# A change to a kernel

A Trainium2 kernel in Tile for eight cores. Each change is traced through the code before it is run; then its result is given, and at the end why.

## The inputs

From the reference program:

~~~python
D_MODEL = 1024
BATCH = 1
SEQ = 512
DEPTH = 2
HEAD_DIM = 64
GRID_W = 64
RMS_EPS = 1e-6
NEG = -1e30
A_PATTERNS = ((128, 1), (512, 4), (2048, 16))
A_GROUPS = 3
A_HEADS = 4
A_W = A_GROUPS * A_HEADS * HEAD_DIM
A_OUT = A_HEADS * HEAD_DIM
B_HEADS = 8
B_W = B_HEADS * HEAD_DIM
B_WIN_ROWS = 8
B_WIN_COLS = 16
B_QCOLS = 16
B_KCOLS = 32
C_Q_HEADS = 8
C_KV_HEADS = 2
C_QW = C_Q_HEADS * HEAD_DIM
C_KVW = C_KV_HEADS * HEAD_DIM
C_QBLOCK = 128
ROPE_THETA = 10000.0
ROPE_AXIS_DIM = HEAD_DIM // 2
T5_BUCKETS = 32
T5_MAX_DIST = 1024
N_BRANCH = 3
GATE_W = N_BRANCH * D_MODEL
IN_SIZES = (A_W, A_W, A_W, B_W, B_W, B_W, C_QW, C_KVW, C_KVW, GATE_W)
IN_W = sum(IN_SIZES)
D_FF = math.ceil(8 * D_MODEL / 3 / 256) * 256
kernel_name = "hybrid_dilated_natten_gqa_gated_encoder"
_drawn_inputs = setup_float32
def setup_float32(seed: int = 0) -> dict:
    key = jax.random.key(0)
    ks = jax.random.split(key, 14)
    f32 = jnp.float32
    nrm = lambda k, shape, s: jax.random.normal(k, shape, f32) * s
    return {
        "x": nrm(ks[0], (BATCH, SEQ, D_MODEL), 1.0),
        "rel_bias_table": nrm(ks[1], (T5_BUCKETS, A_GROUPS * A_HEADS), 0.3),
        "norm1": 1.0 + nrm(ks[2], (DEPTH, D_MODEL), 0.05),
        "w_in": nrm(ks[3], (DEPTH, D_MODEL, IN_W), D_MODEL ** -0.5),
        "qk_gain": 1.0 + nrm(ks[4], (DEPTH, 6, HEAD_DIM), 0.05),
        "nat_rpb": nrm(ks[5], (DEPTH, B_HEADS, 2 * B_WIN_ROWS - 1, 2 * B_WIN_COLS - 1), 0.3),
        "w_br_a": nrm(ks[6], (DEPTH, A_OUT, D_MODEL), A_OUT ** -0.5),
        "w_br_b": nrm(ks[7], (DEPTH, B_W, D_MODEL), B_W ** -0.5),
        "w_br_c": nrm(ks[8], (DEPTH, C_QW, D_MODEL), C_QW ** -0.5),
        "w_o": nrm(ks[9], (DEPTH, D_MODEL, D_MODEL), D_MODEL ** -0.5),
        "norm2": 1.0 + nrm(ks[10], (DEPTH, D_MODEL), 0.05),
        "w_up": nrm(ks[11], (DEPTH, D_MODEL, 2 * D_FF), D_MODEL ** -0.5),
        "w_down": nrm(ks[12], (DEPTH, D_FF, D_MODEL), D_FF ** -0.5),
    }
def setup_float32(seed=0):
    import zlib
    import numpy as np
    out = dict(_drawn_inputs(seed))
    spreads = {}
    factors = {'norm1': 3.735, 'qk_gain': 4.637}
    for name, (base, spread) in spreads.items():
        noise = np.random.default_rng([zlib.crc32(name.encode()), seed]).standard_normal(out[name].shape)
        drawn = base * np.exp(spread * noise) if base else spread * noise
        out[name] = __import__('jax').numpy.asarray(drawn.astype(out[name].dtype))
    for name, factor in factors.items():
        out[name] = (out[name] * factor).astype(out[name].dtype)
    return out
def setup_inputs():
    return {k: jnp.asarray(v).astype(jnp.bfloat16) for k, v in setup_float32(0).items()}
~~~

## The kernel

This version passes the check below. Parts that the changes do not touch are left out, as marked.

~~~python
import math
import ml_dtypes
import numpy as np
import concourse.bass as bass
from concourse import mybir
BF = mybir.dt.bfloat16
F16 = mybir.dt.float16
F32 = mybir.dt.float32
I32 = mybir.dt.int32
AF = mybir.ActivationFunctionType
ALU = mybir.AluOpType
AX = mybir.AxisListType
# ... lines 13 to 15 left out
S, D, L = 512, 1024, 2
# ... lines 17 to 48 left out
def _bmask():
    m = np.zeros((128, 4, 48), np.float32)
    for x in range(128):
        q = 127 - x
        u, a = q // 64, q % 8
        for h in range(2):
            for m2 in range(2):
                qc = 32 * m2 + 4 * a + 2 * h + u
                c0 = min(max(qc - 8, 0), 48)
                for w in range(48):
                    kc = 16 * m2 + w
                    m[x, 2 * h + m2, w] = 0.0 if c0 <= kc < c0 + 16 else NEG
# ... lines 61 to 79 left out
def kernel(tc, ins, outs):
# ... lines 81 to 109 left out
    def after(a, b, dep=nosync):
        tc.add_manual_dep(a.ins, b.ins.name, dep, reason="order")
    with tc.sbuf_pool(name="cst", bufs=1) as cst, \
            tc.sbuf_pool(name="wts", bufs=1) as wts, \
            tc.sbuf_pool(name="gat", bufs=1) as gat, \
            tc.sbuf_pool(name="wk", bufs=1) as wk, \
            tc.sbuf_pool(name="rot", bufs=2) as rp, \
# ... lines 117 to 129 left out
        def st_tile():
            return pst.tile([128, S], F32, name="st")
# ... lines 132 to 147 left out
        identf = load_const(c_identf, [128, 128], F32, "identf", nc.scalar)
# ... lines 149 to 155 left out
        def load_wq(l, wq, blocks):
            for i in blocks:
                nc.sync.dma_start(out=wq[:, :, 64 * i:64 * i + 64], in_=wq_src[l][:, :, bass.ds(WQ_OFF[i], 64)])
# ... lines 159 to 193 left out
        W = {}
# ... lines 195 to 197 left out
        wq0 = wts.tile([128, 8, 960], BF, name="wq")
        W["wq"] = wq0
# ... lines 200 to 238 left out
        gnof = cst.tile([128, 2, L], F32, name="gnof")
        gC = cst.tile([128, L], F32, name="gC")
        xres0 = wk.tile([128, S], F32, name="xres0")
        def prep_gains(last_evac):
            t = nc.vector.tensor_copy(qkf[:], qkg[:])
            after(t, last_evac)
            nc.vector.tensor_scalar(qkf[:, :, 0::2], qkf[:, :, 0::2], 0.125, None, op0=ALU.mult)
            nc.vector.tensor_tensor(qkf[:, :, 2:3], qkf[:, :, 2:3], qkf[:, :, 3:4], ALU.mult)
            nc.vector.tensor_copy(gC[0:64], qkf[0:64, :, 4])
            nc.vector.tensor_copy(gC[64:128], qkf[64:128, :, 5])
        def prep_bias_A():
            for i in range(3):
                pf = st_tile()
# ... lines 252 to 260 left out
            for l in range(L):
                for h in range(2):
                    for m2 in range(2):
                        w0 = 18 - 2 * h - 16 * m2
                        nc.gpsimd.tensor_tensor(
                            bB[:, l, 2 * h + m2], tB[:, l, w0:w0 + 48],
                            bmask[:, 2 * h + m2, :].unsqueeze(2).broadcast_to([128, 48, 8]), ALU.add)
        def prep_residual():
# ... lines 269 to 272 left out
            nc.vector.tensor_copy(gnof[:], gno[:])
        ones_b = cst.tile([128, 128], BF, name="ones_b")
        nc.vector.memset(ones_b[:], 1.0)
        ones_f = cst.tile([128, 128], F32, name="ones_f")
        nc.vector.memset(ones_f[:], 1.0)
        mhalf = cst.tile([128, 4], F32, name="mhalf")
        nc.vector.memset(mhalf[:], -0.5)
        gnf = cst.tile([128, 8], F32, name="gnf")
        nc.vector.tensor_copy(gnf[:], gn[:])
        xg0 = gat.tile([128, 8, S], F16, name="xg")
        ms = wk.tile([128, 4], F32, name="ms")
        sqj = carve(1024)
        for k in range(8):
            pt = (pst if k % 2 else pss).tile([128, S], BF, name="st" if k % 2 else "s")
            for j in range(4):
                nc.tensor.transpose(pt[:, 128 * j:128 * j + 128], xt[:, j, 128 * k:128 * k + 128], ident[:])
            if k % 2:
                act_evac = nc.scalar.activation(xg0[:, k, :], pt[:], AF.Copy, scale=gnf[:, k:k + 1])
            else:
                last_evac = nc.vector.tensor_scalar(xg0[:, k, :], pt[:], gnf[:, k:k + 1], None, op0=ALU.mult)
        pl = nc.scalar.preload_act_table_set("natural_log_exp_and_others")
        for j in range(4):
# ... lines 295 to 310 stand in the diff
        v12 = wk.tile([128, 2, 2, 128], F16, name="v12")
        for t in (vC, v0, vB, v12):
            nc.gpsimd.memset(t[:], 1.0)
        def half(ap, h):
            return ap[:, 256 * h:256 * h + 256]
        class Rstd:
            def __init__(self, ms_ap, rb, h):
                self.rb, self.h = rb, h
                self.m = rp.tile([128, 2], F32, name="rs_m")
                nc.vector.tensor_scalar(self.m[:], ms_ap, 1.0 / D, EPS, op0=ALU.mult, op1=ALU.add)
                self.y = rp.tile([128, 2], F32, name="rs_y")
# ... lines 322 to 328 stand in the diff
                nc.scalar.copy(half(self.rb, self.h), pb[:, 0:256])
        def ss_total(ssG, h):
            mst = rp.tile([128, 2], F32, name="mst")
            nc.vector.tensor_reduce(mst[:], ssG[:, :, 2 * h:2 * h + 2].rearrange("p r j -> p j r"), axis=AX.X, op=ALU.add)
            return mst[:]
        def natpar(ap):
            return ap.rearrange("p (s q i) -> p q s i", s=2, q=2)
        def proj(p, wq, xg, i, h):
            for k in range(8):
                t = nc.tensor.matmul(half(p, h), lhsT=wq[:, k, 128 * i:128 * i + 128], rhs=half(xg[:, k, :], h),
                                     start=k == 0, stop=k == 7)
            return t
        def layer_head(wq, xg, pending):
            ps = [mm_tile() for _ in range(3)]
            proj(ps[0], wq, xg, 0, 0)
            if pending:
                pending()
            proj(ps[1], wq, xg, 1, 0)
            t = proj(ps[2], wq, xg, 2, 0)
            return ps, t
        def layer(l, head, xg, Rs, rb, xres, W, last, G):
            wq = W["wq"]
            pC, pB, pA = head
            proj(pC, wq, xg, 0, 1)
            rs = [Rs[0](), None]
            rs[0].spread()
            proj(pB, wq, xg, 1, 1)
            rs[1] = Rs[1]()
            epsD = r1.tile([128, 4, 128], BF, name="epsD")
            for u in range(4):
                nc.vector.tensor_scalar(epsD[:, u, :], ident[:], rs[u // 2].m[:, u % 2:u % 2 + 1], EPS, op0=ALU.mult, op1=ALU.mult)
            epsf = epsD[:].rearrange("p j t -> p (j t)")
            def square(ps):
# ... lines 362 to 368 stand in the diff
                    for h in range(2):
                        nc.tensor.matmul(pn[:, 256 * h:256 * h + 256], lhsT=ones_b[:],
                                         rhs=natpar(epsf)[:, bass.ds(par, 1), :, :],
# ... lines 372 to 380 stand in the diff
                nc.vector.scalar_tensor_tensor(
                    out=dst, in0=ps, scalar=qkf[lo:lo + 64, l, gi:gi + 1], in1=r, op0=ALU.mult, op1=ALU.mult)
            sqC = square(pC[:])
            pg = r1.tile([128, S], F16, name="pg")
            nc.scalar.activation(pg[:], pC[:], AF.Copy, scale=gC[:, l:l + 1])
# ... lines 386 to 392 stand in the diff
            nc.vector.tensor_tensor(t1[:], prot[:], sinT[:], ALU.mult)
            nc.vector.tensor_tensor(t1[:], t1[:], t2[:], ALU.add)
            nc.vector.tensor_tensor(qaC[0:64, :], t1[0:64, :], r[0:64, :], ALU.mult)
            nc.vector.tensor_tensor(kaC[0:64, :], t1[64:128, :], r[64:128, :], ALU.mult)
            rs[1].spread()
            if l == 0:
                prep_bias_A()
# ... lines 400 to 436 stand in the diff
                      r[64:128, :].rearrange("p (u i) -> p u i", u=4), 1, 1)
            def transpose_v():
                pv = pst.tile([128, S], F16, name="st")
                for j in range(4):
                    nc.tensor.transpose(pv[:, 128 * j:128 * j + 128], vt[:, 128 * j:128 * j + 128], identh[:])
                pvv = pv[:].rearrange("p (j e d) -> p e j d", j=4, e=2)
                nc.vector.tensor_copy(vB[:, :, 0:64], pvv[:, 1])
                nc.scalar.copy(v0[:, :, 0:64], pvv[:, 0])
            def norm_A12():
                r = norm_factor(square(pA12[:]), True)
                for g in range(2):
                    lo = 64 * g
                    apply(qaA[0:64, 1 + g, :], pA12[lo:lo + 64, 0:256], r[lo:lo + 64, 0:256], g, 0)
                    apply(kaA12[0:64, g, :], pA12[lo:lo + 64, 256:512], r[lo:lo + 64, 256:512], g, 1)
            def proj_v12():
                p = mm_tile()
                for s in range(2):
                    for k in range(8):
                        nc.tensor.matmul(p[:, 128 * s:128 * s + 128], lhsT=xg[:, k, bass.ds((2 * s + par) * 128, 128)],
                                         rhs=wq[:, k, 832:960], start=k == 0, stop=k == 7)
                for s in range(2):
                    nc.vector.tensor_scalar(v12[:, s, :, 0:64],
                                            p[:, 128 * s:128 * s + 128].rearrange("p (a d) -> p a d", a=2),
                                            rs[s].y[:, bass.ds(par, 1)], None, op0=ALU.mult)
            def prep_next():
# ... lines 462 to 470 stand in the diff
                if key not in outs_:
                    outs_[key] = mm_tile()
                return outs_[key]
            def recip(po, cols):
                rd = rp.tile([64, 256], F32, name="rd")
                nc.scalar.activation(rd[:, 0:cols], po[64:128, 0:cols], AF.Ln)
                lastact.append(nc.scalar.activation(rd[:, 0:cols], rd[:, 0:cols], AF.Exp, scale=-1.0))
                return rd
            def put_row(nm, st, dst):
                nc.tensor.matmul(st[64:65, 0:128], lhsT=nm[:], rhs=identh[:], start=True, stop=True)
                src = st[64:65, 0:128]
                if len(dst.shape) == 3:
                    src = src.unsqueeze(1).broadcast_to([1, 3, 128])
                nc.vector.tensor_copy(dst, src)
            class TileC:
                def __init__(self, u):
# ... lines 487 to 493 stand in the diff
                    self.st = st_tile()
                    put_row(self.nm, self.st, qaC[64:65, self.qs])
                def ST(self):
                    for j in range(4):
                        nc.tensor.matmul(self.st[:, 128 * j:128 * j + 128], lhsT=kaC[:, 128 * j:128 * j + 128],
                                         rhs=qaC[:, self.qs], start=True, stop=True)
                    self.e = rp.tile([128, S], F16, name="e")
                    nc.scalar.activation(self.e[:], self.st[:], AF.Exp)
                def PV(self):
                    h, uu = self.u // 2, self.u % 2
                    po = out_tile(("C", h))
                    for j in range(4):
                        nc.tensor.matmul(po[:, 128 * uu:128 * uu + 128], lhsT=vC[:, j, :], rhs=self.e[:, 128 * j:128 * j + 128],
                                         start=j == 0, stop=j == 3)
                    if uu:
                        rd = recip(po, 256)
                        pay = rp.tile([64, 256], F16, name="payC")
                        nc.vector.tensor_tensor(pay[:], po[0:64, 0:256], rd[:], ALU.mult)
                        G["send"](("C", h), half_of(oC, h), pay[:], "R (p j) f -> S (R p) j f", {"j": 4})
            class TileB:
                def __init__(self, h, m2):
                    self.h, self.m2 = h, m2
                    self.q0 = 256 * h + 128 * m2
                    self.b = bB[:, l, 2 * h + m2]
                    self.parts = [(1, 0, 8), (0, 0, 6), (2, 6, 8)] if m2 == 0 else [(2, 0, 8), (3, 2, 8), (1, 0, 2)]
                def S(self):
# ... lines 520 to 527 stand in the diff
                    self.st = st_tile()
                    put_row(self.nm, self.st, qaB[64:65, self.q0:self.q0 + 128])
                def ST(self):
                    o = 0
                    self.cols = []
                    av = anti[:].rearrange("p (q a) -> p q a", a=8)
                    qv = qaB[:, self.q0:self.q0 + 128].rearrange("p (q a) -> p q a", a=8)
                    for j, a0, a1 in self.parts:
                        n = 16 * (a1 - a0)
                        wj = 16 * (j - self.m2)
                        dst = self.st[:, o:o + n]
                        nc.tensor.matmul(dst, lhsT=self.b[:, wj:wj + 16, :].rearrange("p w r -> p (w r)"),
                                         rhs=av[:, :, a0:a1], start=True, stop=False)
                        nc.tensor.matmul(dst, lhsT=kaB[:, 128 * j:128 * j + 128], rhs=qv[:, :, a0:a1],
                                         start=False, stop=True)
                        self.cols.append((j, a0, a1, o, n))
                        o += n
                    self.e = rp.tile([128, S], F16, name="e")
                    nc.scalar.activation(self.e[:, 0:o], self.st[:, 0:o], AF.Exp)
                def PV(self):
                    po = out_tile(("B", self.h))
                    pov = po[:, 128 * self.m2:128 * self.m2 + 128].rearrange("p (q a) -> p q a", a=8)
                    for i, (j, a0, a1, o, n) in enumerate(self.cols):
                        nc.tensor.matmul(pov[:, :, a0:a1], lhsT=vB[:, j, :], rhs=self.e[:, o:o + n],
                                         start=i == 0, stop=i == 2)
                    if self.m2:
                        rd = recip(po, 256)
                        pay = rp.tile([64, 256], F16, name="payB")
                        pv_ = pay[:].rearrange("p (q m a) -> p q m a", m=2, a=8)
                        for m in range(2):
                            sl = slice(128 * m, 128 * m + 128)
                            nc.vector.tensor_tensor(pv_[:, :, m, :], po[0:64, sl].rearrange("p (q a) -> p q a", a=8),
                                                    rd[:, sl].rearrange("p (q a) -> p q a", a=8), ALU.mult)
                        G["send"](("B", self.h), half_of(oB, self.h), pay[:], "R (p j) f -> S (R p) j f", {"j": 4})
            class TileA:
                i0 = [0, 16, 48, 64]
                def __init__(self, s):
                    self.s, self.qs = s, slice(128 * s, 128 * s + 128)
                def S(self):
# ... lines 567 to 576 stand in the diff
                    nc.vector.tensor_reduce(m2[:, 1:2], s1[:, 0:256], axis=AX.X, op=ALU.max)
                    self.nm = rp.tile([128, 1], F16, name="nm")
                    nc.vector.tensor_reduce(self.nm[:], m2[:], axis=AX.X, op=ALU.max, negate=True)
                def row(self):
                    self.st = st_tile()
                    put_row(self.nm, self.st, qaA[64:65, :, self.qs])
                def ST(self):
                    s, qs, st, i0 = self.s, self.qs, self.st, self.i0
                    for kt in range(4):
                        o = 64 * kt
                        nc.tensor.matmul(st[:, o:o + 64], lhsT=ba0[:, s, 128 * kt:128 * kt + 128], rhs=anti[:, i0[kt]:i0[kt] + 64],
                                         start=True, stop=False)
                        nc.tensor.matmul(st[:, o:o + 64], lhsT=kaA0[:, 128 * kt:128 * kt + 128],
                                         rhs=qaA[:, 0, 128 * s + i0[kt]:128 * s + i0[kt] + 64], start=False, stop=True)
                    for g in range(2):
                        o = 256 + 128 * g
                        nc.tensor.matmul(st[:, o:o + 128], lhsT=ba12[:, g, :], rhs=anti[:], start=True, stop=False)
                        nc.tensor.matmul(st[:, o:o + 128], lhsT=kaA12[:, g, qs], rhs=qaA[:, 1 + g, qs], start=False, stop=True)
                    self.e = rp.tile([128, S], F16, name="e")
                    nc.scalar.activation(self.e[:], st[:], AF.Exp)
                def PV(self):
                    s, i0, e = self.s, self.i0, self.e
                    po = out_tile(("A", s))
                    for g in range(2):
                        o = 256 + 128 * g
                        nc.tensor.matmul(po[:, 0:128], lhsT=v12[:, s, g, :], rhs=e[:, o:o + 128], start=g == 0, stop=False)
                    for kt in range(4):
                        o = 64 * kt
                        nc.tensor.matmul(po[:, i0[kt]:i0[kt] + 64], lhsT=v0[:, kt, :], rhs=e[:, o:o + 64],
                                         start=False, stop=kt == 3)
                    rd = recip(po, 128)
                    pay = rp.tile([64, 128], F16, name="payA")
                    nc.vector.tensor_tensor(pay[:], po[0:64, 0:128], rd[:, 0:128], ALU.mult)
                    G["send"](("A", s), G["oA"][:, :, s, :], pay[:], "R p f -> S p R f", None)
            oC, oB, oA = G["oC"], G["oB"], G["oA"]
            def half_of(t, h):
                return t[:, :, 256 * h:256 * h + 256]
            sig = {}
            def gate_pieces(h):
                sg = r1.tile([128, 3, 256], F16, name=f"sig{h}")
                sig[h] = sg
                st_ = {}
                def sigmoid(p, b0, nb):
                    z = rp.tile([128, 2, 256], F32, name="z")
# ... lines 621 to 627 stand in the diff
                def piece(b, kk):
                    def f():
                        key = "bc" if b else "a"
                        if key not in st_:
                            st_[key] = mm_tile()
                        p = half(st_[key], max(b - 1, 0))
                        for k in range(4 * kk, 4 * kk + 4):
                            nc.tensor.matmul(p, lhsT=W["wg"][:, k, b, :], rhs=half(xg[:, k, :], h), start=k == 0, stop=k == 7)
                        if b == 1 and kk == 1:
                            sigmoid(st_["bc"], 1, 2)
                        if b == 0 and kk == 1:
                            sigmoid(st_["a"], 0, 1)
                    return f
                return [piece(b, kk) for b in (2, 1, 0) for kk in range(2)]
            mrg = {}
            def br_BC(h):
                G["wait"](("C", h), half_of(oC, h))
                p = mm_tile()
                for j in range(4):
                    nc.tensor.matmul(half(p, 1), lhsT=W["wC"][:, j, :], rhs=half(oC[:, j, :], h), start=j == 0, stop=j == 3)
                G["wait"](("B", h), half_of(oB, h))
                for j in range(4):
                    nc.tensor.matmul(half(p, 0), lhsT=W["wB"][:, j, :], rhs=half(oB[:, j, :], h), start=j == 0, stop=j == 3)
                t = rp.tile([128, 2, 256], F16, name="mac")
                nc.vector.tensor_tensor(t[:], p[:].rearrange("p (b t) -> p b t", b=2), sig[h][:, 1:3, :], ALU.mult)
                m_ = rp.tile([128, 256], F16, name="macs")
                nc.vector.tensor_tensor(m_[:], t[:, 0, :], t[:, 1, :], ALU.add)
                mrg[h] = m_
            def br_A(h):
                G["wait"](("A", h), oA[:, :, h, :])
                p = mm_tile()
                for p_ in range(2):
                    for hd in range(4):
                        nc.tensor.matmul(p[:, 128 * p_:128 * p_ + 128], lhsT=W["wa"][:, hd, :], rhs=oA[:, 2 * hd + p_, h, :],
                                         start=hd == 0, stop=hd == 3)
                ma = rp.tile([128, 256], F16, name="ma")
                nc.vector.tensor_tensor(ma[:], p[:, 0:256], sig[h][:, 0, :], ALU.mult)
                m_ = rp.tile([128, 256], F16, name="mrg")
                nc.vector.tensor_tensor(m_[:], ma[:], mrg[h][:], ALU.add)
                G["send"](("M", h), half_of(G["mG"], h), m_[:], "R (p j) f -> S (R p) j f", {"j": 8})
            x1 = wk.tile([128, S], F32, name="x1")
            def send_x(key, h, p, gain, prev_g, prev, xnew, xdst, ssdst):
                hs = slice(256 * h, 256 * h + 256)
                xb = rp.tile([128, 256], F16, name="xb")
                nc.vector.scalar_tensor_tensor(out=xb[:], in0=p, scalar=gain, in1=prev_g[:, hs], op0=ALU.mult, op1=ALU.add)
                G["send"]((key, h), xdst[:, :, hs], xb[:], "R p f -> S p R f", None)
                nc.vector.tensor_tensor(xnew[:, hs], p, prev[:, hs], ALU.add)
                sq = rp.tile([128, 256], BF, name="xsq")
                nc.scalar.activation(sq[:], xnew[:, hs], AF.Square)
                def finish_ss():
                    pq = st_tile()
                    for j in range(2):
                        nc.tensor.matmul(pq[:, j:j + 1], lhsT=sq[:, 128 * j:128 * j + 128], rhs=ones_b[:, 0:1], start=True, stop=True)
                    ss = rp.tile([128, 2], F32, name="ss")
                    nc.vector.tensor_copy(ss[:], pq[:, 0:2])
                    G["send"]((key + "s", h), ssdst[:, :, 2 * h:2 * h + 2], ss[:], "R p f -> S p R f", None)
                return finish_ss
            xg2, ssG, mG = G["xg2"], G["ssG"], G["mG"]
            def w_out(h):
                G["wait"](("M", h), half_of(mG, h))
                p = mm_tile()
# ... lines 689 to 710 stand in the diff
                    tiles[i - 1].row()
                if i < 10:
                    tiles[i].S()
                for f in fill[i]:
                    f()
                if 1 <= i <= 10:
# ... lines 717 to 726 stand in the diff
            rb2 = wk.tile([128, S], F32, name="rb2")
            aG = G["aG"]
            pl = nc.scalar.preload_act_table_set("silu_and_others")
            for t in lastact[-4:]:
                after(pl, t)
            lasts = [None]
            def up_mm(h, c, mid=None):
                fn = (128, 128, 96)[c]
                hs = slice(256 * h, 256 * h + 256)
                if c == 0:
                    G["wait"](("X", h), xg2[:, :, hs])
                p = mm_tile()
                for i in range(2):
                    for k in range(8):
                        nc.tensor.matmul(half(p[0:fn], i), lhsT=W["wu"][:, k, i, 128 * c:128 * c + fn], rhs=xg2[:, k, hs],
                                         start=k == 0, stop=k == 7)
                    if mid and i == 0:
                        mid()
                return p
            def up_rstd(h):
                G["wait"](("Xs", h), ssG[:, :, 2 * h:2 * h + 2])
                return Rstd(ss_total(ssG, h), rb2, h).spread
            def up_act(h, c, p):
                fn = (128, 128, 96)[c]
                hs = slice(256 * h, 256 * h + 256)
                sa = rp.tile([128, 256], F32, name="sa")
                nc.vector.tensor_tensor(sa[0:fn], half(p[0:fn], 0), rb2[0:fn, hs], ALU.mult)
                sg = rp.tile([128, 256], F16, name="sg")
                lasts[0] = nc.scalar.activation(sg[0:fn], sa[0:fn], AF.Silu)
                after(lasts[0], pl)
                sb = rp.tile([128, 256], F16, name="sb")
                nc.vector.tensor_tensor(sb[0:fn], half(p[0:fn], 1), rb2[0:fn, hs], ALU.mult)
                act = rp.tile([128, 256], F16, name="act")
                nc.vector.tensor_tensor(act[0:fn], sg[0:fn], sb[0:fn], ALU.mult)
                jn = fn // 16
                G["send"](("U%d" % c, h), aG[:, 8 * c:8 * c + jn, hs], act[0:fn], "R (p j) f -> S (R p) j f", {"j": jn})
            def wait_act(h):
# ... lines 764 to 771 stand in the diff
            up_act(0, 2, p2)
            p0 = up_mm(1, 0)
            p1 = up_mm(1, 1, up_rstd(1))
            up_act(1, 0, p0)
            up_act(1, 1, p1)
# ... lines 777 to 783 stand in the diff
                fss = None
                for h in range(2):
                    wait_act(h)
                    p = mm_tile()
                    for j in range(22):
                        nc.tensor.matmul(p[:, 0:256], lhsT=W["wd"][:, j, :], rhs=half(aG[:, j, :], h), start=j == 0, stop=j == 21)
                        if j == 11 and fss:
                            fss()
                    fss = send_x("Y", h, p[:, 0:256], gnof[:, 0, l + 1:l + 2], x1g, x1, x2, G["xgn"], G["ssn"])
                return x2, fss
            fin = G["fin"]
            for t in range(4):
                if t % 2 == 0:
                    wait_act(t // 2)
                ts_ = slice(128 * t, 128 * t + 128)
                p = mm_tile()
                nc.tensor.matmul(p[:, 0:128], lhsT=x1[:, ts_], rhs=identf[:], start=True, stop=False)
                for j in range(22):
                    nc.tensor.matmul(p[:, 0:128], lhsT=aG[:, j, ts_], rhs=W["wd"][:, j, :], start=False, stop=j == 21)
                xo2 = rp.tile([128, 128], BF, name="xo2")
                nc.vector.tensor_copy(xo2[:], p[:, 0:128])
# ... lines 805 to 808 left out
        xg = xg0
        prev_ss = None
        for l in range(L):
# ... lines 812 to 828 left out
            else:
                fin = gat.tile([128, 8, S], F16, name="xg")[:].bitcast(BF).rearrange("p a b -> p (a b)").rearrange(
# ... lines 831 to 834 left out
            rb = wk.tile([128, S], F32, name="rb")
            with tc.collective(replica_groups=GROUP, shared_outs=shared, sems=len(keys)) as cc:
# ... lines 837 to 844 left out
                if l == 0:
                    head, _ = layer_head(W["wq"], xg0, None)
                    Rs = [lambda h=h: Rstd(ms[:, 2 * h:2 * h + 2], rb, h) for h in range(2)]
                    Wl = W
                else:
                    Rs = [lambda h=h: Rstd(ss_total(prev_ss, h), rb, h) for h in range(2)]
# ... lines 851 to 854 left out
                    Wl = Lazy(wq=W["next"])
                res = layer(l, head, xg, Rs, rb, xres0 if l == 0 else x2, Wl, last, G)
                if not last:
# ... lines 858 to 863 left out
                    xg, prev_ss = xgn, ssn
# ... lines 865 to 870 left out
~~~

## The check

Each version is built for the chip and then run in the instruction-level simulator with its race detector on. The run must end, and the outputs must be finite and agree with the reference within bounds. A version can fail by a data race, a semaphore race, a deadlock, NaN or inf, wrong values, a read of memory that it has not written, or a refusal by the build. The simulator fills memory that was never written with NaN and refuses most reads of bytes that still belong to an earlier tile. Tile gives a tile its slot at its first write; tiles of one tag take their slots in the order in which the code first writes them, while other ready work may be reordered; a deadlock over slots is found when the kernel is built.

## Change 1, to the kernel above

~~~diff
--- before.py
+++ after.py
@@ -295,16 +295,17 @@
             t = nc.scalar.activation(sqj, xt[:, j, :], AF.Square, accum_out=ms[:, j:j + 1])
             after(t, act_evac)
         prep_gains(last_evac)
-        qaC = wk.tile([65, S], F16, name="qaC")
-        kaC = wk.tile([65, S], F16, name="kaC")
-        qaB = wk.tile([65, S], F16, name="qaB")
-        kaB = wk.tile([65, S], F16, name="kaB")
-        qaA = wk.tile([65, 3, 256], F16, name="qaA")
-        kaA0 = wk.tile([65, S], F16, name="kaA0")
-        kaA12 = wk.tile([65, 2, 256], F16, name="kaA12")
-        for t in (kaC, kaB, kaA0):
-            nc.gpsimd.memset(t[64:65, :], 1.0)
-        nc.gpsimd.memset(kaA12[64:65], 1.0)
+        qaC = wk.tile([128, S], F16, name="qaC")
+        kaC = wk.tile([128, S], F16, name="kaC")
+        qaB = wk.tile([128, S], F16, name="qaB")
+        kaB = wk.tile([128, S], F16, name="kaB")
+        qaA = wk.tile([128, 3, 256], F16, name="qaA")
+        kaA0 = wk.tile([128, S], F16, name="kaA0")
+        kaA12 = wk.tile([128, 2, 256], F16, name="kaA12")
+        for t in (qaC, kaC, qaB, kaB, qaA, kaA0, kaA12):
+            nc.gpsimd.memset(t[64:128], 0.0)
+        for t in (kaC, kaB, kaA0, kaA12):
+            nc.gpsimd.memset(t[64:65], 1.0)
         vC = wk.tile([128, 4, 128], F16, name="vC")
         v0 = wk.tile([128, 4, 128], F16, name="v0")
         vB = wk.tile([128, 4, 128], F16, name="vB")
@@ -322,7 +323,7 @@
                 nc.gpsimd.tensor_tensor(self.y[:], self.m[:], mhalf[:, 0:2], ALU.pow)
                 self.dg = rp.tile([128, 2, 128], F32, name="dg")
                 for j in range(2):
-                    nc.gpsimd.tensor_scalar(self.dg[:, j, :], identf[:], self.y[:, j:j + 1], None, op0=ALU.mult)
+                    nc.vector.tensor_scalar(self.dg[:, j, :], identf[:], self.y[:, j:j + 1], None, op0=ALU.mult)
             def spread(self):
                 pb = st_tile()
                 nc.tensor.matmul(pb[:, 0:256], lhsT=ones_f[:], rhs=self.dg[:].rearrange("p j t -> p (j t)"), start=True, stop=True)
@@ -362,7 +363,7 @@
                 sq = rp.tile([128, S], BF, name="sq")
                 nc.scalar.activation(sq[:], ps, AF.Square)
                 return sq
-            def norm_factor(sq, parity):
+            def norm_factor(sq, parity, rdt=F32):
                 pn = s_tile()
                 nc.tensor.matmul(pn[:], lhsT=blk1[:], rhs=sq[:], start=True, stop=False)
                 if parity:
@@ -372,9 +373,10 @@
                                          start=False, stop=h == 1)
                 else:
                     nc.tensor.matmul(pn[:], lhsT=ones_b[:], rhs=epsf, start=False, stop=True)
-                r = rp.tile([128, S], F32, name="r")
-                nc.scalar.activation(r[:], pn[:], AF.Ln)
-                nc.scalar.activation(r[:], r[:], AF.Exp, scale=-0.5)
+                lg = rp.tile([128, S], F32, name="lg")
+                nc.scalar.activation(lg[:], pn[:], AF.Ln)
+                r = rp.tile([128, S], rdt, name="r16" if rdt == F16 else "r")
+                nc.scalar.activation(r[:], lg[:], AF.Exp, scale=-0.5)
                 return r
             def apply(dst, ps, r, hf, gi):
                 lo = 64 * hf
@@ -386,7 +388,9 @@
             prot = s_tile()
             nc.tensor.matmul(prot[:], lhsT=rotT[:], rhs=pg[:], start=True, stop=True)
             proj(pA, wq, xg, 2, 1)
-            r = norm_factor(sqC, False)
+            sqB, sqA = square(pB[:]), square(pA[:])
+            r = norm_factor(sqC, False, F16)
+            r_B = norm_factor(sqB, False)
             t1 = r1.tile([128, S], F16, name="rt1")
             t2 = r1.tile([128, S], F16, name="rt2")
             nc.vector.tensor_tensor(t2[:], pg[:], cosT[:], ALU.mult)
@@ -400,37 +404,40 @@
             pV = mm_tile()
             for k in range(8):
                 nc.tensor.matmul(pV[:], lhsT=wq[:, k, 384:512], rhs=xg[:, k, :], start=k == 0, stop=k == 7)
-            r_B = norm_factor(square(pB[:]), False)
             vt = r1.tile([128, S], F16, name="vt")
-            nc.vector.tensor_tensor(vt[0:64, :].rearrange("p (i u) -> p u i", u=4),
-                                    pV[0:64, :].rearrange("p (u i) -> p u i", u=4),
-                                    rb[0:64, :].rearrange("p (u i) -> p u i", u=4), ALU.mult)
-            nc.vector.tensor_tensor(vt[64:128, :].rearrange("p (a u r) -> p u r a", u=4, r=8),
-                                    pV[64:128, :].rearrange("p (u r a) -> p u r a", u=4, r=8),
-                                    rb[64:128, :].rearrange("p (u r a) -> p u r a", u=4, r=8), ALU.mult)
-            pVC = st_tile()
-            for u in range(4):
-                for k in range(8):
-                    nc.tensor.matmul(pVC[:, 64 * u:64 * u + 64], lhsT=xg[:, k, 128 * u:128 * u + 128],
-                                     rhs=wq[:, k, 512:576], start=k == 0, stop=k == 7)
-            for u in range(4):
-                nc.scalar.activation(vC[:, u, 0:64], pVC[:, 64 * u:64 * u + 64], AF.Copy, scale=rs[u // 2].y[:, u % 2:u % 2 + 1])
-            for h in range(2):
-                for m2 in range(2):
-                    o = 256 * h + 128 * m2
-                    def qv(ap):
-                        return half(ap, h).rearrange("p (q m a) -> p q m a", m=2, a=8)[:, :, m2, :]
-                    apply(qaB[0:64, o:o + 128].rearrange("p (q a) -> p q a", a=8), qv(pB[0:64, :]), qv(r_B[0:64, :]), 0, 2)
-            nc.vector.tensor_tensor(kaB[0:64, :].rearrange("p (a u r) -> p u r a", u=4, r=8),
-                                    pB[64:128, :].rearrange("p (u r a) -> p u r a", u=4, r=8),
-                                    r_B[64:128, :].rearrange("p (u r a) -> p u r a", u=4, r=8), ALU.mult)
+            def scale_v():
+                nc.vector.tensor_tensor(vt[0:64, :].rearrange("p (i u) -> p u i", u=4),
+                                        pV[0:64, :].rearrange("p (u i) -> p u i", u=4),
+                                        rb[0:64, :].rearrange("p (u i) -> p u i", u=4), ALU.mult)
+                nc.vector.tensor_tensor(vt[64:128, :].rearrange("p (a u r) -> p u r a", u=4, r=8),
+                                        pV[64:128, :].rearrange("p (u r a) -> p u r a", u=4, r=8),
+                                        rb[64:128, :].rearrange("p (u r a) -> p u r a", u=4, r=8), ALU.mult)
+            def proj_VC():
+                pVC = st_tile()
+                for u in range(4):
+                    for k in range(8):
+                        nc.tensor.matmul(pVC[:, 64 * u:64 * u + 64], lhsT=xg[:, k, 128 * u:128 * u + 128],
+                                         rhs=wq[:, k, 512:576], start=k == 0, stop=k == 7)
+                for u in range(4):
+                    nc.scalar.activation(vC[:, u, 0:64], pVC[:, 64 * u:64 * u + 64], AF.Copy, scale=rs[u // 2].y[:, u % 2:u % 2 + 1])
+            def queries_B():
+                for h in range(2):
+                    for m2 in range(2):
+                        o = 256 * h + 128 * m2
+                        def qv(ap):
+                            return half(ap, h).rearrange("p (q m a) -> p q m a", m=2, a=8)[:, :, m2, :]
+                        apply(qaB[0:64, o:o + 128].rearrange("p (q a) -> p q a", a=8), qv(pB[0:64, :]), qv(r_B[0:64, :]), 0, 2)
+            def keys_B():
+                nc.vector.tensor_tensor(kaB[0:64, :].rearrange("p (a u r) -> p u r a", u=4, r=8),
+                                        pB[64:128, :].rearrange("p (u r a) -> p u r a", u=4, r=8),
+                                        r_B[64:128, :].rearrange("p (u r a) -> p u r a", u=4, r=8), ALU.mult)
             pA12 = mm_tile()
             def proj_A12(h):
                 for k in range(8):
                     nc.tensor.matmul(half(pA12, h), lhsT=wq[:, k, 576 + 128 * h:704 + 128 * h],
                                      rhs=natpar(xg[:, k, :])[:, bass.ds(par, 1), :, :], start=k == 0, stop=k == 7)
             def norm_A0():
-                r = norm_factor(square(pA[:]), False)
+                r = norm_factor(sqA, False)
                 apply(qaA[0:64, 0, :].rearrange("p (o s i) -> p o s i", o=1, s=2),
                       natpar(pA[0:64, :])[:, bass.ds(par, 1)], natpar(r[0:64, :])[:, bass.ds(par, 1)], 0, 0)
                 apply(kaA0[0:64, :].rearrange("p (i u) -> p u i", u=4), pA[64:128, :].rearrange("p (u i) -> p u i", u=4),
@@ -462,9 +469,12 @@
                 prep_residual()
                 W["next"] = wts.tile([128, 8, 960], BF, name="wq")
                 load_wq(1, W["next"], range(15))
+                scale_res()
             xresg = wk.tile([128, S], F32, name="xresg")
             def scale_res():
                 nc.gpsimd.tensor_tensor(xresg[:], xres[:], gnof[:, 1, l:l + 1].broadcast_to([128, S]), ALU.mult)
+            if l:
+                scale_res()
             lastact = []
             outs_ = {}
             def out_tile(key):
@@ -487,7 +497,7 @@
                     self.u, self.qs = u, slice(128 * u, 128 * u + 128)
                 def S(self):
                     sc = s_tile()
-                    nc.tensor.matmul(sc[:], lhsT=qaC[0:64, self.qs], rhs=kaC[0:64, :], start=True, stop=True)
+                    nc.tensor.matmul(sc[:], lhsT=qaC[:, self.qs], rhs=kaC[:], start=True, stop=True)
                     self.nm = rp.tile([128, 1], F16, name="nm")
                     nc.vector.tensor_reduce(self.nm[:], sc[:], axis=AX.X, op=ALU.max, negate=True)
                 def row(self):
@@ -520,8 +530,8 @@
                     sc = s_tile()
                     w = 8 * self.m2
                     nc.tensor.matmul(sc[:, 0:320], lhsT=anti[:], rhs=self.b[:, w:w + 40, :], start=True, stop=False)
-                    nc.tensor.matmul(sc[:, 0:320], lhsT=qaB[0:64, self.q0:self.q0 + 128],
-                                     rhs=kaB[0:64, 192 * self.m2:192 * self.m2 + 320], start=False, stop=True)
+                    nc.tensor.matmul(sc[:, 0:320], lhsT=qaB[:, self.q0:self.q0 + 128],
+                                     rhs=kaB[:, 192 * self.m2:192 * self.m2 + 320], start=False, stop=True)
                     self.nm = rp.tile([128, 1], F16, name="nm")
                     nc.vector.tensor_reduce(self.nm[:], sc[:, 0:320], axis=AX.X, op=ALU.max, negate=True)
                 def row(self):
@@ -567,10 +577,10 @@
                     s, qs = self.s, self.qs
                     s0, s1 = s_tile(), s_tile()
                     nc.tensor.matmul(s0[:], lhsT=anti[:], rhs=ba0[:, s, :], start=True, stop=False)
-                    nc.tensor.matmul(s0[:], lhsT=qaA[0:64, 0, qs], rhs=kaA0[0:64, :], start=False, stop=True)
+                    nc.tensor.matmul(s0[:], lhsT=qaA[:, 0, qs], rhs=kaA0[:], start=False, stop=True)
                     nc.tensor.matmul(s1[:, 0:256], lhsT=anti[:], rhs=ba12[:].rearrange("p g t -> p (g t)"), start=True, stop=False)
                     for g in range(2):
-                        nc.tensor.matmul(s1[:, 128 * g:128 * g + 128], lhsT=qaA[0:64, 1 + g, qs], rhs=kaA12[0:64, g, qs],
+                        nc.tensor.matmul(s1[:, 128 * g:128 * g + 128], lhsT=qaA[:, 1 + g, qs], rhs=kaA12[:, g, qs],
                                          start=False, stop=g == 1)
                     m2 = rp.tile([128, 2], F32, name="m2")
                     nc.vector.tensor_reduce(m2[:, 0:1], s0[:], axis=AX.X, op=ALU.max)
@@ -621,7 +631,7 @@
                     zf = z[:, 0:nb, :]
                     nc.vector.tensor_tensor(zf, p[:, 0:256 * nb].rearrange("p (b t) -> p b t", b=nb),
                                             half(rb, h).unsqueeze(1).broadcast_to([128, nb, 256]), ALU.mult)
-                    nc.gpsimd.tensor_scalar(zf, zf, -80.0, None, op0=ALU.max)
+                    nc.vector.tensor_scalar(zf, zf, -80.0, None, op0=ALU.max)
                     nc.scalar.activation(zf, zf, AF.Exp, scale=-1.0)
                     nc.scalar.activation(zf, zf, AF.Ln, bias=1.0)
                     lastact.append(nc.scalar.activation(sg[:, b0:b0 + nb, :], zf, AF.Exp, scale=-1.0))
@@ -689,22 +699,22 @@
                 for j in range(8):
                     nc.tensor.matmul(p[:, 0:256], lhsT=W["wo"][:, j, :], rhs=half(mG[:, j, :], h), start=j == 0, stop=j == 7)
                 return send_x("X", h, p[:, 0:256], gnof[:, 1, l:l + 1], xresg, xres, x1, xg2, ssG)
-            tiles = [TileC(0), TileC(1), TileB(0, 0), TileB(0, 1), TileC(2),
-                     TileA(0), TileC(3), TileB(1, 0), TileB(1, 1), TileA(1)]
+            tiles = [TileC(0), TileC(1), TileB(0, 0), TileB(0, 1), TileA(0),
+                     TileC(2), TileC(3), TileB(1, 0), TileB(1, 1), TileA(1)]
             ga, gb = gate_pieces(0), gate_pieces(1)
             fill = {
-                0: [lambda: proj_A12(0)],
-                1: [lambda: proj_A12(1), norm_A0],
-                2: [transpose_v],
-                3: [norm_A12, proj_v12] + ([prep_next] if l == 0 else []),
-                4: [scale_res, ga[0], ga[1]],
-                5: [ga[2], ga[3]],
-                6: [ga[4]],
-                7: [ga[5], gb[0]],
-                8: [gb[1], lambda: br_BC(0)],
-                9: [gb[2], gb[3]],
-                10: [gb[4], lambda: br_A(0)],
-                11: [gb[5]],
+                0: [queries_B, norm_A0, proj_VC],
+                1: [keys_B, lambda: proj_A12(0), scale_v],
+                2: [lambda: proj_A12(1)],
+                3: [transpose_v, norm_A12],
+                4: [proj_v12] + ([prep_next] if l == 0 else []),
+                5: [ga[0], ga[1]],
+                6: [ga[2], ga[3]],
+                7: [ga[4], ga[5]],
+                8: [gb[0], lambda: br_BC(0)],
+                9: [gb[1], lambda: br_A(0)],
+                10: [gb[2], gb[3]],
+                11: [],
             }
             for i in range(12):
                 if 1 <= i <= 10:
@@ -717,10 +727,14 @@
                     tiles[i - 1].ST()
                 if i >= 2:
                     tiles[i - 2].PV()
+            fss0 = w_out(0)
+            gb[4]()
+            gb[5]()
             br_BC(1)
-            fss0 = w_out(0)
+            fss0()
             br_A(1)
-            fss0()
+            for t in (qaC, qaB, qaA):
+                nc.gpsimd.memset(t[64:65], 0.0)
             x1g = None
             if not last:
                 x1g = wk.tile([128, S], F32, name="x1g")
@@ -764,8 +778,9 @@
                 for c, jn in enumerate((8, 8, 6)):
                     G["wait"](("U%d" % c, h), aG[:, 8 * c:8 * c + jn, 256 * h:256 * h + 256])
             p0 = up_mm(0, 0)
+            spread = up_rstd(0)
             fss1 = w_out(1)
-            p1 = up_mm(0, 1, up_rstd(0))
+            p1 = up_mm(0, 1, spread)
             up_act(0, 0, p0)
             up_act(0, 1, p1)
             p2 = up_mm(0, 2, fss1)
@@ -777,7 +792,7 @@
             p2 = up_mm(1, 2)
             up_act(1, 2, p2)
             if not last:
-                nc.gpsimd.tensor_tensor(x1g[:], x1[:], gnof[:, 0, l + 1:l + 2].broadcast_to([128, S]), ALU.mult)
+                nc.vector.tensor_scalar(x1g[:], x1[:], gnof[:, 0, l + 1:l + 2], None, op0=ALU.mult)
                 pl = nc.scalar.preload_act_table_set("natural_log_exp_and_others")
                 after(pl, lasts[0])
                 x2 = wk.tile([128, S], F32, name="x2")
~~~

### Trace

**Step 1. The hunks, in order.**
- The seven q/k tiles grow from 65 to 128 partitions. Rows 64:128 get a zero memset, then row 64 of the k tiles gets 1.0.
- `dg` moves from GpSimd to VectorE.
- `norm_factor` gets a new tag `lg` and an optional F16 result under tag `r16`.
- `sqB` and `sqA` are taken early, and `r_B` moves before the rotation.
- V scaling, the VC projection and the B queries/keys become closures; `norm_A0` uses `sqA`.
- `scale_res` is called from `prep_next` (l = 0) or directly (l = 1).
- The C, B and A score matmuls contract over 128 rows.
- The -80 clamp moves to VectorE.
- Tile order and `fill` are rewritten.
- `w_out(0)`, `gb[4]`, `gb[5]`, `br_BC(1)`, `fss0`, `br_A(1)` are reordered, and row 64 of the q tiles is rezeroed.
- `up_rstd(0)` moves before `w_out(1)`.
- `x1g` moves to VectorE.

**Step 2. Are rows 64:127 always written before S reads them?**
`nc.gpsimd.memset(t[64:128], 0.0)` covers all seven tiles, and rows 0:64 are written by the apply and rotation lines. The k tiles then get 1.0 in row 64. Both memsets of a k tile touch partition 64, which belongs to Q7 core 4 both times, and Tile tracks the overlap. Nothing unwritten is read.

**Step 3. Does the ones row of k corrupt the scores?**
S adds q row 64 times 1.0, so q row 64 has to be 0 at S. `TileC(0).S` runs at i=0, and its `row()` writes `qaC[64:65, 0:128]` at i=1. `TileC(1).S` at i=1 reads columns 128:256, still zero. `TileB` uses disjoint `q0` ranges 0, 128, 256, 384, and `TileA` uses `qs` 0:128 and 128:256. ST reads row 64 with nm, and rows 65:127 contribute 0·0.
Layer 1 finds nm left from layer 0 unless it is cleared. The loop `for t in (qaC, qaB, qaA): nc.gpsimd.memset(t[64:65], 0.0)` stands after every ST and before the next layer, so the tracked write-after-read and read-after-write edges order it.

**Step 4. Three `sq` tiles with two slots: a deadlock?**
sqC takes slot 0 and sqB slot 1. sqA must wait for sqC's reader, the `blk1` matmul in `norm_factor(sqC, ...)`, which is traced later. That matmul needs sqC, `blk1` and an `s` bank, none of which depends on sqA. Tile may place ready work ahead of the blocked write, so the wait is satisfiable. The fourth `sq`, in `norm_A12`, needs sqB, which is read by then.

**Step 5. The `s` banks.**
The order is prot, pn(C), pn(B). If there are two banks, pn(B) waits at most for prot's reader, `t1 = prot * sinT`. That needs only prot and the constant, not pn(B) or r. With one bank, pn(C) waits for the same reader. There is no cycle either way.

**Step 6. `r`, `lg`, `r16`.**
Tag `r` now runs r_B, A0, A12. r_B is read by `queries_B` (fill 0) and `keys_B` (fill 1), and A12 is written at fill 3. Two slots suffice.
`lg` is written by Ln and read by Exp directly after it. F16 r is about 0.27 if `blk1` averages over the head, far from overflow. Its rounding, at most 2^-11 relative, is of the size of the F16 rounding already in `t1` and `qaC`. Logits of some tens move by a few hundredths at worst, which looks tolerable.
Space grows by 2·2048 for `lg` and 2·1024 for `r16`, 6 KiB per partition. Going from 65 to 128 partitions costs nothing, since those bytes are reserved on all partitions anyway. The total cannot be formed, because pools and constants are left out.

**Step 7. Producers before consumers in the new `fill`.**
- TileB(0,0).S at i=2 needs qaB (fill 0) and kaB (fill 1): present.
- PV of TileC(0) at i=2 needs vC from `proj_VC` (fill 0).
- `transpose_v` at 3 needs vt from `scale_v` (fill 1). PV of the first TileB comes at i=4.
- TileA(0) is now index 4. S at i=4 runs before fill 4 and needs `norm_A0` (0) and `norm_A12` (3): both done. PV at i=6 needs v12 from fill 4 and v0 from fill 3.
- `br_BC(0)` at 8 needs C0 (sent i=3), B0 (i=5) and sig rows 1:3 from ga[3] (i=6).
- `br_A(0)` at 9 needs A0 (i=6) and ga[5] (i=7).
- `br_BC(1)` needs gb[3] (i=10); `br_A(1)` needs gb[5], called before it.

**Step 8. The `mm` tag, supposing four slots.**
The first writes run pC, pB, pA, pV, A12, outC0, v12 product, outB0, bc, outA0, a, outC1, bc', BC(0), A(0), outB1, outA1, w_out.
- outC0 at i=2 finds a slot: pB is finished by `keys_B` at fill 1.
- The v12 product at i=4 finds another: pA is finished at fill 0.
- outB0 finds another: pV is finished at fill 1.
- bc at i=5 finds another: A12 is finished at fill 3.
- outA0 at i=6 finds another: outC0 is finished at i=3.
- outB1 at i=9 finds another: outC1 is finished at i=8.

Each needed release precedes its user in code order, so no loop arises. The slot count itself is in a left-out line.

**Step 9. Weight and residual reuse.**
`W["next"]` shares the single `wq` slot. Its loads are traced in `prep_next`, after `proj_v12` in the same list, and all other wq readers are earlier. `scale_res` is defined before `fill` runs, and follows `prep_residual`, which writes `gnof`; `xres0` is presumably written in its left-out lines. In layer 1 the direct call follows the definition, and x2 was written by layer 0 from local data, so a blocked GpSimd does not hold up its own producer.

**Step 10. Cross-core waits.**
`w_out(0)` waits for M0, sent by `br_A(0)` at i=9 on every core, and C1, B1 and A1 are sent before it. `fss0` sends Xs0 before `br_A(1)`. `up_rstd(0)` waits for Xs0 before `w_out(1)`, whose M1 was already sent by `br_A(1)`. Every wait has its send earlier in the same program, so the eight equal programs do not block each other. The helper bodies are left out.
`rs_m`, `rs_y` and `dg` get a third tile in `up_rstd(0)`; `rs[0].y` was last read by `proj_v12`.

**Step 11. Table preload.**
The last four of `lastact` are gb[3], recip B1, recip A1, gb[5]. Earlier the same four activations were covered, in another order. The silu preload still follows the final Exp of each of them.

**Step 12. Operand legality of the moved operations.**
`dg`, `zf` and `x1g` on VectorE use SBUF fp32 with an immediate or a `[128,1]` fp32 scalar. The 128-row matmuls pair equal K: `qaA[:, 0, qs]` with `kaA0[:]`, and `qaB` [128,128] with `kaB` [128,320]. The write `kaC = t1[64:128] * r[64:128]` has both inputs starting on partition 64, so they share a quadrant, which the Trainium skill asks of two SBUF inputs on VectorE.

**Step 13. Weighing.**
No fault is found in the printed lines. The riskiest new access is S reading q row 64 in layer 1, closed by the end-of-layer memset. What remains open is the 6 KiB of growth against an unseen total, and the slot counts. The forecast is that the version passes.

Verdict before the run: it passes the check (chance of passing: 82 in 100).

### Result

The version passed the check.

## Why change 1 passed

A near version read memory that it had not written, or went out of bounds:

~~~text
concourse.bass_interp.WorkerFailure: Worker process crashed during simulation: 1 (exit code 1), 2 (exit code 1), 3 (exit code 1), 4 (exit code 1), 5 (exit code 1), 6 (exit code 1), 7 (exit code 1), 8 (exit code 1)
Worker 1 raised RuntimeError: Attempt to read data for sbuf tensor xres0_203 (id: 32) accessed memory that's uninitialized
(The other workers' errors are in this exception's `raised`, and on stderr.)
~~~

From that version to this one:

~~~diff
--- before.py
+++ after.py
@@ -470,6 +470,10 @@
                 W["next"] = wts.tile([128, 8, 960], BF, name="wq")
                 load_wq(1, W["next"], range(15))
+                scale_res()
             xresg = wk.tile([128, S], F32, name="xresg")
-            nc.gpsimd.tensor_tensor(xresg[:], xres[:], gnof[:, 1, l:l + 1].broadcast_to([128, S]), ALU.mult)
+            def scale_res():
+                nc.gpsimd.tensor_tensor(xresg[:], xres[:], gnof[:, 1, l:l + 1].broadcast_to([128, S]), ALU.mult)
+            if l:
+                scale_res()
             lastact = []
             outs_ = {}
~~~

The near version broke at `xresg`. Its product reads `xres`, which is `xres0` in layer 0, and `gnof`. `gnof` is written in `prep_residual` by `nc.vector.tensor_copy(gnof[:], gno[:])`. The lines that fill `xres0` are left out, but the two runs place them between the read's old place and its new one, and among the calls traced there `prep_residual` is the one that fits.

`prep_residual` runs only through `prep_next`, at fill 4. The near version issued `nc.gpsimd.tensor_tensor(xresg[:], xres[:], ...)` inline, where `xresg` is created, before the `fill` loop starts. A Tile dependency follows the order in which instructions are traced, so this read had no earlier writer to wait for. The later write could only be ordered behind it. The run reported `xres0_203` as uninitialized. That read-before-write rule comes from the code order and the message together.

This version wraps the product in `scale_res`. Layer 0 calls it as the last line of `prep_next`, after `prep_residual()`. Layer 1 never calls `prep_next`, so `if l: scale_res()` issues it at once; there `xres` is `x2`, already written by layer 0's `send_x`. Each layer therefore makes the product exactly once, after its inputs. The starting kernel was protected by listing `scale_res` in fill 4, behind `prep_next` in fill 3.

The trace in hindsight. Step 9 decided it: the layer 0 `scale_res` "follows `prep_residual`". It leaned on left-out lines for `xres0` ("presumably written"), a doubt that the pass settles together with the near version's message. Step 13 ranked q row 64 as the riskiest access; that is a different risk from the one the near version met.

Step 9 is false at "from local data": `x2` is `x1` plus a product over `aG`, which the peers send and `wait_act` waits for. Its conclusion stands for another reason: the sends that fill `aG` are traced in layer 0, before layer 1's `scale_res`.

Step 2 is false at "belongs to Q7 core 4 both times": cores count from the operand's start partition, 64 in both memsets, so it is core 0 both times. Its "apply and rotation lines" also misses `kaB`, written by a plain `tensor_tensor` in `keys_B`.

Step 6's 0.27 and step 8's four slots were guesses. The pass settles that space and slots suffice, and that rounding does in the simulator; it settles nothing about rounding on the chip.

To carry over. When a computation is moved earlier or out of a closure, find the call that writes each of its inputs and check, for each layer separately, that this call is traced before the new place of the read.
